# A change to a kernel

A Trainium2 kernel in raw Bass. Each change is traced through the code before it is run; then its result is given, and at the end why.

## The inputs

From the reference program:

~~~python
D_MODEL = 2048
BATCH = 1
SEQ = 256
DEPTH = 2
HEAD_DIM = 64
BLOCK = 128
GROUP_WIDTH = D_MODEL // 4
MIX_WIDTH = 4 * GROUP_WIDTH
ROPE_THETA = 10000.0
NEG_INF = -1e30
LN_EPS = 1e-5
RMS_EPS = 1e-5
A_HEADS = GROUP_WIDTH // HEAD_DIM
A_KV_HEADS = 2
SWA_WINDOW = 128
B_HEADS = GROUP_WIDTH // (2 * HEAD_DIM)
B_VDIM = 2 * HEAD_DIM
C_HEADS = GROUP_WIDTH // HEAD_DIM
DILATION_PAIRS = ((128, 1), (512, 4), (2048, 16))
D_HEADS = GROUP_WIDTH // HEAD_DIM
IDX_HEADS = 8
IDX_DIM = 64
DSA_TOPK_MAX = 256
PEER_HEADS = 8
PEER_TOPK = 16
N_KEYS = 128
N_EXPERTS = N_KEYS * N_KEYS
PEER_QDIM = 256
PEER_HALF = PEER_QDIM // 2
PEER_BLOCK = 128
ALPHA = (2 * DEPTH) ** 0.25
BETA = (8 * DEPTH) ** -0.25
VALUE_SLOTS = (2, 5, 8, 11)
IN_WIDTH = sum(IN_SPLITS)
kernel_name = 'hybrid_headgroup_swa_diff_dilated_dsa_peer_deepnorm'
_drawn_inputs = setup_inputs
def setup_inputs(seed: int = 0) -> dict:
    key = jax.random.key(seed)
    ks = jax.random.split(key, 14)
    f = jnp.float32
    offsets = np.concatenate([[0], np.cumsum(IN_SPLITS)])
    col_scale = np.ones((IN_WIDTH,), np.float32)
    for slot in VALUE_SLOTS:
        col_scale[offsets[slot]:offsets[slot + 1]] = BETA
    x = jax.random.normal(ks[0], (BATCH, SEQ, D_MODEL), f)
    w_in = jax.random.normal(ks[1], (DEPTH, D_MODEL, IN_WIDTH), f) * (D_MODEL ** -0.5) * jnp.asarray(col_scale)
    attn_sinks = 0.5 * jax.random.normal(ks[2], (DEPTH, A_HEADS), f)
    diff_lambda = 0.1 * jax.random.normal(ks[3], (DEPTH, 4, HEAD_DIM), f)
    diff_norm_g = 1.0 + 0.02 * jax.random.normal(ks[4], (DEPTH, B_VDIM), f)
    w_out = jax.random.normal(ks[5], (DEPTH, MIX_WIDTH, D_MODEL), f) * (MIX_WIDTH ** -0.5) * BETA
    ln1_g = 1.0 + 0.02 * jax.random.normal(ks[6], (DEPTH, D_MODEL), f)
    ln1_b = 0.02 * jax.random.normal(ks[7], (DEPTH, D_MODEL), f)
    peer_wq = jax.random.normal(ks[8], (DEPTH, D_MODEL, PEER_HEADS * PEER_QDIM), f) * (D_MODEL ** -0.5)
    peer_keys = jax.random.normal(ks[9], (DEPTH, PEER_HEADS, 2, N_KEYS, PEER_HALF), f) * (PEER_HALF ** -0.5)
    peer_u = jax.random.normal(ks[10], (DEPTH, N_EXPERTS, D_MODEL), f) * (D_MODEL ** -0.5)
    peer_v = jax.random.normal(ks[11], (DEPTH, N_EXPERTS, D_MODEL), f) * BETA * (PEER_HEADS ** -0.5)
    ln2_g = 1.0 + 0.02 * jax.random.normal(ks[12], (DEPTH, D_MODEL), f)
    ln2_b = 0.02 * jax.random.normal(ks[13], (DEPTH, D_MODEL), f)
    return {'x': x, 'w_in': w_in, 'attn_sinks': attn_sinks, 'diff_lambda': diff_lambda,
            'diff_norm_g': diff_norm_g, 'w_out': w_out, 'ln1_g': ln1_g, 'ln1_b': ln1_b,
            'peer_wq': peer_wq, 'peer_keys': peer_keys, 'peer_u': peer_u, 'peer_v': peer_v,
            'ln2_g': ln2_g, 'ln2_b': ln2_b}
def setup_inputs(seed=0):
    import zlib
    import numpy as np
    out = dict(_drawn_inputs(seed))
    spreads = {}
    factors = {'attn_sinks': 8.0, 'diff_lambda': 5.29, 'diff_norm_g': 7.636}
    for name, (base, spread) in spreads.items():
        noise = np.random.default_rng([zlib.crc32(name.encode()), seed]).standard_normal(out[name].shape)
        drawn = base * np.exp(spread * noise) if base else spread * noise
        out[name] = __import__('jax').numpy.asarray(drawn.astype(out[name].dtype))
    for name, factor in factors.items():
        out[name] = (out[name] * factor).astype(out[name].dtype)
    return out
~~~

## The kernel

This version passes the check below. Parts that the changes do not touch are left out, as marked.

~~~python
from contextlib import ExitStack
import math
import numpy as np
import concourse.bass as bass
from concourse import mybir
F32 = mybir.dt.float32
F32R = mybir.dt.float32r
U32 = mybir.dt.uint32
ALU = mybir.AluOpType
ACT = mybir.ActivationFunctionType
AX = mybir.AxisListType.X
P = 128
DEPTH, D, L = 2, 2048, 256
NB = L // P
DC = D // P
W = 512
# ... lines 17 to 20 left out
NRAW, NSPLIT = 4, 4
TINY = 1.2e-38
BODY = 2 * NRAW
# ... lines 24 to 34 left out
NG_IN = 10
KC = HT // W
HPG = DC // KC
NT = NE // P
N_IN, N_OUT, N_WQ, N_U, N_V = NG_IN * HPG, D // W * HPG, D // W * HPG, 2 * NT, 2 * NT
AT_IN = 0
AT_OUT = AT_IN + N_IN
AT_WQ = AT_OUT + N_OUT
AT_U = AT_WQ + N_WQ
AT_V = AT_U + N_U
N_HALVES = AT_V + N_V
# ... lines 46 to 49 left out
AHEAD = NSPLIT - 1
N_WARM = 12
N_SLOTS = AT_OUT + HPG
# ... lines 53 to 106 left out
def build(nc, x_in, x_t_in, w_in, w_out, wq, keys, u_t, v_t, ln, sinks, lamp, subg, layer_consts,
# ... lines 108 to 119 left out
    with ExitStack() as ctx:
# ... lines 121 to 125 left out
        raw = [sb(f"raw{i}", [P, TILE]) for i in range(NRAW)]
# ... lines 127 to 151 left out
        ah = [xh[:, i, :] for i in range(NRAW)]
        al = [xl[:, i, :] for i in range(NRAW)]
# ... lines 154 to 182 left out
        wide_hi, wide_lo = hi + wide[0::2], lo + wide[1::2]
# ... lines 184 to 218 left out
        first_in = [ctx.enter_context(nc.semaphore(f"first_in{i}")) for i in range(NRAW)]
# ... lines 220 to 242 left out
        with nc.Block() as block:
            for layer in range(DEPTH):
                def sem(name):
                    return ctx.enter_context(nc.semaphore(f"{name}_{layer}"))
                raw_in = [sem(f"raw_in{i}") for i in range(NRAW)]
# ... lines 248 to 268 left out
                    s = t[bass.ds(layer, 1)]
                    if len(t.shape) == 2:
                        return s
                    names = [f"d{i}" for i in range(len(t.shape) - 1)]
                    return s.rearrange(f"a {' '.join(names)} -> (a {names[0]}) {' '.join(names[1:])}")
                @block.sync
                def _(sp):
                    if layer == 0:
                        sp.dma_start(ident[:], eye).then_inc(eye_in, 16)
                        for j in range(BODY):
                            cols = slice(j % 2 * HT, (j % 2 + 1) * HT)
                            sp.dma_start(raw[j // 2][:, cols], w_in[0, j // 2][:, cols]).then_inc(first_half_in[j], 16)
                            sp.dma_start(x_t[:, 2 * j:2 * j + 2, :], x_t_in[:, 2 * j:2 * j + 2, :]).then_inc(x_t_in_sem[j], 16)
                    else:
                        sp.wait_ge(prev["prod_done"], NT)
                    def load(src, at, i, j):
                        sp.wait_ge(lo_done, i * BODY + (at + 2 * j + 2 - BODY))
                        sp.dma_start(raw[j][:], src(i * NRAW + j)).then_inc(raw_in[j], 16)
                    def tiles(t):
                        def src(m):
                            return t[bass.ds(layer, 1), bass.ds(m, 1)].rearrange("a b p n -> (a b p) n")
                        return src
                    def stream(t, at, count, lo_i=0):
# ... lines 292 to 297 stand in the diff
                    sp.dma_start(trig.rearrange("p a b c -> p (a b c)"), rope).then_inc(par_in, 16)
                    if layer:
                        sp.wait_ge(ln_root, NB)
                    sp.dma_start(lay_b, layer_consts[bass.ds(layer, 1)].partition_broadcast(P)).then_inc(par_in, 16)
                    def zero(n):
# ... lines 303 to 309 stand in the diff
                    sp.dma_start(bias_dil, masks[2]).then_inc(mask_in, 16)
                    if not layer:
                        sp.wait_ge(zeros_set, 1)
                    with sp.Fori(2, N_IN // BODY) as i:
                        for j in range(NRAW):
                            load(tiles(w_in), AT_IN, i, j)
                            if j % 2:
                                zero((i - 2) * 2 + j // 2)
                    if not layer:
                        sp.dma_start(x[:], x_in).then_inc(x_got, 16)
                        sp.dma_start(iota_k[:], iota.partition_broadcast(P)).then_inc(iota_in, 16)
                    sp.dma_start(cols_1[:], ln_cols[bass.ds(layer, 1), 0].rearrange("a p c n -> (a p) c n")).then_inc(cols_in, 16)
                    stream(w_out, AT_OUT, N_OUT)
                    for i in range(2):
                        for j in range(NRAW):
                            load(tiles(wq), AT_WQ, i, j)
                    sp.wait_ge(half_used, AT_WQ + HPG)
                    sp.dma_start(ln_gb, ln[bass.ds(layer, 1), 0:1].rearrange("a b c n -> (a b) (c n)").partition_broadcast(P)
                                 ).then_inc(ln_in, 16)
                    sp.dma_start(keys_sb, of_layer(keys)).then_inc(keys_in, 16)
                    stream(wq, AT_WQ, N_WQ, 2)
                    stream(u_t, AT_U, N_U)
                    for s in scattered:
                        sp.wait_ge(s, PH * N_SCATTER)
                    def side(m, j, first=False):
                        if not first:
# ... lines 336 to 339 left out
                    for s in gelu_stored:
                        sp.wait_ge(s, 16 * (NT // 2 - 2 * NRAW))
                    for j in range(NRAW):
                        side(j, j, first=True)
                    for j in range(NRAW):
                        load(tiles(v_t), AT_V, 0, j)
# ... lines 346 to 349 left out
                    def second(i):
                        for j in range(NRAW):
                            side(i * NRAW + j, j)
                            load(tiles(v_t), AT_V, i, j)
                    with sp.Fori(1, NT // NRAW - 2) as i:
                        second(i)
                    second(NT // NRAW - 2)
                    sp.dma_start(cols_2[:], ln_cols[bass.ds(layer, 1), 1].rearrange("a p c n -> (a p) c n")).then_inc(cols_in, 16)
                    second(NT // NRAW - 1)
                    if layer + 1 < DEPTH:
                        for j in range(NRAW):
                            sp.wait_ge(lo_done, N_HALVES - BODY + 2 * j + 2)
                            sp.dma_start(raw[j][:], w_in[layer + 1, j]).then_inc(first_in[j], 16)
                @block.tensor
                def _(pe):
                    def turn_step(r, src, k):
# ... lines 366 to 369 left out
                        elif n >= 4:
# ... lines 371 to 373 left out
                        elif r != 1 and k % 2 == 0:
# ... lines 375 to 401 left out
                    def tokens_by_half(n, j, kc, banks, first_c, last_c, width=W, blocks=range(NB), release=True, v=None):
                        v = j % NSPLIT if v is None else v
                        pe.wait_ge(lo_done, n + 1)
                        for c4 in range(KC):
                            c = kc * KC + c4
                            for b in blocks:
                                st_h, st_l = xh[:, c, b * P:(b + 1) * P], xl[:, c, b * P:(b + 1) * P]
                                mh, ml = woven(wide_hi[v], c4, width), woven(wide_lo[v], c4, width)
# ... lines 410 to 422 left out
                    def scores(pair):
# ... lines 424 to 427 left out
                        elif pair[0]:
# ... lines 429 to 481 left out
                    def in_half(n):
# ... lines 483 to 487 left out
                        tokens_by_half(AT_IN + n, kc, kc, [bank[2 * (p % 2)], bank[2 * (p % 2) + 1]], 0, DC - 1,
                                       4 * HD + V_B if p == G_MIX else W)
                    def out_half(g, kc, **only):
                        return tokens_by_half(AT_OUT + g * HPG + kc, kc, kc, [bank[2 * (g % 2)], bank[2 * (g % 2) + 1]], 0, DC - 1,
# ... lines 492 to 498 left out
                    for t in range(N_SLOTS):
# ... lines 500 to 511 left out
                        if t < AT_OUT:
                            in_half(t)
                        else:
                            pe.wait_ge(turn_lo, DC // 2 + t - AT_OUT + 1)
                            if t == AT_OUT:
                                pe.wait_ge(v_stored, NB)
                            out_half(0, t - AT_OUT)
# ... lines 519 to 572 left out
                    def hidden(i, j, first=False):
                        pe.wait_ge(lo_done, i * BODY + (AT_U + j + 1))
                        if j % 2 == 0 and not first:
                            pe.wait_ge(summed, i * NRAW + (j // 2 - 1))
# ... lines 577 to 581 left out
                    for j in range(BODY):
                        pe.wait_ge(keys_stored, 1 if j < 2 else 2 if j < 4 else 8)
                        hidden(0, j, first=j < 4)
                    with pe.Fori(1, N_U // BODY) as i:
                        for j in range(BODY):
                            hidden(i, j)
                    def products(b, j, v, start=False, stop=False, qs=(0, 1)):
                        a_h, a_l = ah[j // 2][:, b * P:(b + 1) * P], al[j // 2][:, b * P:(b + 1) * P]
                        for q in qs:
                            y = bank[4 * b + 2 * (j % 2) + q][:]
                            vh, vl = woven(wide_hi[v], q), woven(wide_lo[v], q)
# ... lines 593 to 596 left out
                    def gather(i, j, start=False):
                        m, half = j // 2, j % 2
                        pe.wait_ge(lo_done, i * BODY + (AT_V + j + 1))
                        if half == 0:
                            pe.wait_ge(al_done, i * NRAW + (m + 1))
# ... lines 602 to 608 left out
                    with pe.Fori(1, N_V // BODY - 1) as i:
                        for j in range(BODY):
                            gather(i, j)
                    for j in range(BODY):
                        pe.wait_ge(lo_done, N_HALVES - BODY + j + 1)
                        if j % 2 == 0:
                            pe.wait_ge(al_done, NT - NRAW + j // 2 + 1)
# ... lines 616 to 626 left out
                def _(act):
# ... lines 628 to 630 left out
                    def split_hi(at, i, j, first=False, to=None):
                        if at == AT_IN and isinstance(i, int) and i == 0:
                            if layer:
                                act.wait_ge(first_in[j // 2], 16)
                            else:
                                act.wait_ge(first_half_in[j], 16)
                            if layer and j < NSPLIT:
                                act.wait_ge(prev["half_used"], N_HALVES - BODY + j + 1)
                        else:
                            act.wait_ge(raw_in[j // 2], i * 16 + at // BODY * 16)
                        if to is None:
                            to = hi[j % NSPLIT]
                        if not first:
                            act.wait_ge(half_used, i * BODY + (at + j + 1 - NSPLIT))
                        half = raw[j // 2][:, (j % 2) * HT:(j % 2 + 1) * HT]
                        act.activation(to[:], half, ACT.Copy).then_inc(hi_done, 1)
                    turns_before = DC // 2 if layer else 0
                    def turn_high(r, k):
# ... lines 649 to 652 left out
                        if r == 1 and k < 4:
                            act.wait_ge(head_out, 2 * k + 2)
                            act.wait_ge(half_used, AT_IN + N_IN - HPG + k + 1)
# ... lines 656 to 686 left out
                    def store_probs(kind, h):
# ... lines 688 to 690 left out
                        elif kind == "C":
# ... lines 692 to 698 left out
                    def store_v(g, at):
                        act.wait_ge(half_used, AT_IN + HPG * (g + 1))
# ... lines 701 to 715 left out
                    def split_query(j):
                        act.wait_ge(half_used, AT_WQ - HPG + j + 1)
                        split_hi(AT_WQ, j // BODY, j % BODY, first=True, to=wide_hi[j % BODY])
# ... lines 719 to 732 left out
                    def root(k, b):
                        act.wait_ge(ln_var, k * NB + b + 1)
                        act.activation(norm[:, b, 2:3], norm[:, b, 1:2], ACT.Sqrt, bias=lay_b[:, 2:3]).then_inc(ln_root, 1)
                    def normalize(k, b, qs):
                        act.wait_ge(ln_factors, k * NB + b + 1)
                        for q in qs:
                            cols = x[:, b, q * W:(q + 1) * W]
                            act.activation(cols, cols, ACT.Identity, bias=norm[:, b, 4:5], scale=norm[:, b, 3:4]).then_inc(normed_act, 1)
                    if layer:
                        act.wait_ge(cleared, layer)
                        split_hi(AT_IN, 0, 0, first=True)
                        split_hi(AT_IN, 0, 1, first=True)
                        root(0, 0)
                        normalize(0, 0, range(D // W))
                        split_hi(AT_IN, 0, 2, first=True)
                        root(0, 1)
                        normalize(0, 1, (0, 2))
                        act.wait_ge(prev["cols_in"], 32)
                    for k in range(DC // 2):
                        if not layer and k < NSPLIT:
                            split_hi(AT_IN, 0, k, first=True)
                        elif layer and k == 1:
# ... lines 755 to 761 stand in the diff
                        act.wait_ge(scored, n + 1)
                        if n >= 4:
                            act.wait_ge(iacc, NB * (n - 3))
                        act.activation(pm[n % 4], bank[4 + n % 2][:, 0:HEAD_COLS], ACT.Relu).then_inc(irelu, 1)
                    def exps(n):
                        kind, h, part = ITEMS[n]
                        for b in range(NB):
                            i = NB * head_item(n) + b
                            cols = pm[n % 4][:, block_cols[b]]
                            act.wait_ge(masked_done, i + 1)
                            act.activation(cols, cols, ACT.Exp, bias=st[:, 0, i:i + 1], scale=-1.0,
                                           accum_out=st[:, 1, i:i + 1]).then_inc(exp_done, 1)
                            if kind == "A":
                                act.activation(small[:, 80 + NB * h + b:81 + NB * h + b], sinks_b[:, h:h + 1], ACT.Exp,
                                               bias=st[:, 0, i:i + 1]).then_inc(sink_exp, 1)
                    def weigh(n):
                        kind, h, part = ITEMS[n]
                        if kind == "B":
                            return
                        act.wait_ge(summed_up, WEIGHTED_NO[kind, h] + 1)
                        for b in range(NB):
                            i = NB * head_item(n) + b
                            cols = pm[n % 4][:, block_cols[b]]
                            act.activation(cols, cols, ACT.Identity, scale=st[:, 2, i:i + 1]).then_inc(weighted, 1)
                    def squares(h):
                        act.wait_ge(head_out, VALUE_NO["B", h] + 1)
                        for b in range(NB):
                            act.activation(ra[b][:, h * 2 * HD:(h + 1) * 2 * HD], mixed_b[:, b, 2 * HD * h:2 * HD * (h + 1)],
# ... lines 790 to 796 stand in the diff
                        for n in ITEM_AT.get(t - 1, ()):
                            if n >= N_INDEX:
                                weigh(n)
                        if t in TURN_AT:
                            kind, h, b = TURN_AT[t]
                            if kind == "rope":
                                store_rope(h, b)
                            else:
                                store_probs(kind, h)
                        if t in MIXED_TURN_AT:
                            turn_high(1, MIXED_TURN_AT.index(t))
                        if t == LAMBDA_AT:
                            act.wait_ge(lam_sum, 2)
                            act.activation(small[:, 2:4], small[:, 0:2], ACT.Exp).then_inc(lam_exp, 1)
                        if t == HPG * (G_BV + 1):
                            store_v(G_BV, V_B)
                        if t == HPG * (G_CV + 1):
                            store_v(G_CV, V_C)
                        if t in SQUARES_AT:
                            squares(SQUARES_AT.index(t))
                        if t == ROOT_AT:
                            act.wait_ge(rms_sum, 8)
                            act.activation(small[:, 48:56], small[:, 40:48], ACT.Sqrt, bias=lay_b[:, 2:3],
# ... lines 820 to 826 left out
                    for m in range(HPG + AHEAD, N_OUT - NSPLIT):
                        split_hi(AT_OUT, m // BODY, m % BODY)
                    act.wait_ge(half_used, AT_OUT + HPG)
                    for m in range(N_OUT - NSPLIT, N_OUT):
                        split_hi(AT_OUT, m // BODY, m % BODY, first=True, to=wide_hi[m % BODY])
# ... lines 832 to 852 left out
                    for m in range(BODY + NSPLIT, N_WQ):
                        split_hi(AT_WQ, m // BODY, m % BODY)
# ... lines 855 to 858 left out
                    for j in range(NSPLIT - 1):
                        split_hi(AT_U, 0, j)
                    store_q_group(3)
                    split_hi(AT_U, 0, NSPLIT - 1)
                    for k in range(8):
                        act.wait_ge(keyed, k + 1)
                        act.activation(key_s[k // 4][:, 4 * (k % 4):4 * (k % 4) + 4, :],
                                       bank[k][:].rearrange("p (a n) -> p a n", a=4), ACT.Copy).then_inc(keys_stored, 1)
                    def take_cross(i, m, rounds, first=False):
                        act.wait_ge(half_used, i * BODY + (AT_U + 2 * m + 2))
                        if not first:
                            act.wait_ge(gelu_stored[m % 2], rounds * 16)
                        act.activation(in_blocks(gelu_out[m % 2][:]), by_block(bank[m % 2][:, L:2 * L]), ACT.Copy).then_inc(crossed, 1)
                    def gelu(i, m):
                        act.wait_ge(summed, i * NRAW + (m + 1))
                        act.activation(gelu_out[m % 2][:], gelu_out[m % 2][:], ACT.Gelu).then_inc(gelu_done, 1)
                        act.wait_ge(gelu_done, i * NRAW + (m + 1))
                        act.dma_start(g_dram[bass.ds(i * NRAW + m, 1)].rearrange("a p t -> (a p) t"), gelu_out[m % 2][:]
                                      ).then_inc(gelu_stored[m % 2], 16)
                    def half_body(i, j, first=False, last=False):
                        if j % 2:
                            take_cross(i, j // 2, i * 2 + j // 2 // 2, first=first and j < 4)
                        ahead = j + NSPLIT
                        if not last or ahead < BODY:
# ... lines 883 to 888 stand in the diff
                            gelu(i, j // 2)
                    def gate_exps(n):
                        top_s = sel[:, 2, n % NB, n // NB * GROUP:(n // NB + 1) * GROUP]
                        act.wait_ge(gate_arg, n + 1)
                        act.activation(top_s, top_s, ACT.Exp).then_inc(gate_exp, 1)
                    for i in range(NB * PH):
                        for j in range(BODY):
                            half_body(i, j, first=(i == 0))
                            if j == BODY - 2 and i % 2:
                                gate_exps(i // 2)
                    with act.Fori(NB * quarter, 4 * quarter - 1) as i:
                        for j in range(BODY):
                            half_body(i, j)
                    def a_high(i, m):
                        act.wait_ge(prod_done, i * NRAW + (m + 1))
# ... lines 904 to 924 stand in the diff
                def _(pool):
                    if not layer:
                        pool.memset(zeros, 0.0).then_inc(zeros_set, 1)
                    for r in range(N_ROPED):
                        for b in range(NB):
                            pool.wait_ge(rope_parts, NB * r + b + 1)
                            if r != G_MIX:
                                pool.tensor_tensor(ra[b], ra[b], rb, ALU.add).then_inc(roped, 1)
                            else:
                                dup = ra[b].rearrange("p (h r e) -> p h r e", r=2, e=HD)
                                cos_part = rb[:, 0:4 * HD].rearrange("p (h e) -> p h e", e=HD)
                                sin_part = rb[:, 4 * HD:8 * HD].rearrange("p (h e) -> p h e", e=HD)
                                pool.tensor_tensor(dup[:, :, 0, :], cos_part, sin_part, ALU.add)
                                pool.tensor_tensor(dup[:, :, 1, :], cos_part, sin_part, ALU.add).then_inc(roped, 1)
                    def scatter(b, h):
                        if h:
                            pool.wait_ge(scattered[b], h * N_SCATTER)
                        for k in range(h * PK, (h + 1) * PK):
                            pool.indirect_dma_start(out=gate_dram[layer].rearrange("i p t -> (i p t)").unsqueeze(1),
                                                    out_offset=bass.IndirectOffsetOnAxis(ap=slots[:, b, k:k + 1], axis=0),
                                                    in_=sel[:, 2, b, k:k + 1], in_offset=None,
                                                    bounds_check=NE * L - 1, compute_op=ALU.add).then_inc(scattered[b], 16)
# ... lines 947 to 956 left out
                def _(dve):
# ... lines 958 to 964 left out
                    def split_lo(at, i, j, v=None):
                        dve.wait_ge(hi_done, i * BODY + (at + j + 1))
                        half = raw[j // 2][:, (j % 2) * HT:(j % 2 + 1) * HT]
                        v = j % NSPLIT if v is None else v
                        dve.tensor_tensor(wide_lo[v][:], half, wide_hi[v][:].bitcast(F32), ALU.subtract).then_inc(lo_done, 1)
                    def turn_low(r, k):
# ... lines 971 to 975 left out
                        elif r == 1 and k < 4:
                            full = mixed_t[:, two, :].rearrange("p a b -> p (a b)")
                        elif r != 1 and k % 2 == 0:
                            full = turn_f[0]
                        elif r != 1:
# ... lines 981 to 989 left out
                    def rotate(r, b):
                        dve.wait_ge(half_used, AT_IN + HPG * (r + 1))
# ... lines 992 to 1031 left out
                    def normalize(b, qs):
                        for q in qs:
                            cols = x[:, b, q * W:(q + 1) * W]
                            dve.tensor_scalar(cols, cols, norm[:, b, 0:1], norm[:, b, 3:4], ALU.subtract, ALU.mult
                                              ).then_inc(normed_dve, 1)
                    if layer:
                        dve.wait_ge(cleared, layer)
                        for b in range(NB):
                            for q in range(D // W):
                                dve.wait_ge(prev["y_done"], b * (D // W) + q + 1)
                                n = moments(b, q, onto_residual(b, q, bank[4 * b + q][:]))
                            spread(b, n)
                            if b == 0:
                                factors(0, 0)
                                split_lo(AT_IN, 0, 0)
                                split_lo(AT_IN, 0, 1)
                        factors(0, 1)
                        normalize(1, (1, 3))
                        dve.wait_ge(prev["cols_in"], 32)
                        dve.wait_ge(prev["ln_in"], 32)
                    norm_1 = 1 if layer else 0
                    for k in range(DC // 2):
                        if k < NSPLIT and not (layer and k < 2):
# ... lines 1055 to 1061 stand in the diff
                        if n < NB * D // W:
                            q, b = n // NB, n % NB
                            cols = x[:, b, q * W:(q + 1) * W]
                            ahead = mark(dve.tensor_tensor(cols, cols, rows[:, 0, q * W:(q + 1) * W], ALU.mult))
                        if n:
                            q, b = (n - 1) // NB, (n - 1) % NB
                            cols = x[:, b, q * W:(q + 1) * W]
                            own(scaled[n - 1])
                            scaled["all"] = mark(dve.tensor_tensor(cols, cols, rows[:, 1, q * W:(q + 1) * W], ALU.add))
                        if n < NB * D // W:
                            scaled[n] = ahead
                    neg_lam = small[:, 5:6]
                    def lambda_sums():
                        mark(dve.tensor_tensor_reduce(out=lamp_b[:, 0:HD], in0=lamp_b[:, 0:HD], in1=lamp_b[:, HD:2 * HD], scale=1.0,
                                                      scalar=0.0, op0=ALU.mult, op1=ALU.add, accum_out=small[:, 0:1]))
                        dve.tensor_tensor_reduce(out=lamp_b[:, 2 * HD:3 * HD], in0=lamp_b[:, 2 * HD:3 * HD], in1=lamp_b[:, 3 * HD:4 * HD],
                                                 scale=1.0, scalar=0.0, op0=ALU.mult, op1=ALU.add,
                                                 accum_out=small[:, 1:2]).then_inc(lam_sum, 2)
                    def head_constants():
                        dve.wait_ge(lam_exp, 1)
                        own(mark(dve.tensor_tensor(small[:, 4:5], small[:, 2:3], small[:, 3:4], ALU.subtract)))
                        own(mark(dve.tensor_tensor(neg_lam, small[:, 4:5], lay_b[:, 0:1], ALU.add)))
                        own(mark(dve.tensor_scalar(neg_lam, neg_lam, -1.0, None, ALU.mult)))
# ... lines 1085 to 1105 left out
                    def top_round(r):
# ... lines 1107 to 1110 left out
                        for b in range(NB):
                            if r == 2 * TOPK // 8:
                                last = dve.tensor_scalar(bias_dsa[b], iscore[b], TAKEN / 2, -NEG, ALU.is_gt, ALU.mult)
                            elif r > 2 * TOPK // 8:
                                last = dve.tensor_tensor(bias_dsa[b], bias_dsa[b], bias_causal[:, L - width[b]:L], ALU.add)
                            elif r % 2 == 0:
# ... lines 1117 to 1122 left out
                    def pm_free(n):
# ... lines 1124 to 1126 left out
                        elif part == 1:
# ... lines 1128 to 1142 left out
                    def row_sums(n):
# ... lines 1144 to 1154 left out
                        first = i - NB
                        own(mark(dve.reciprocal(st[:, 2, first:i + NB], st[:, 1, first:i + NB])))
# ... lines 1157 to 1161 left out
                        for b in range(NB):
                            cols = plus[:, block_cols[b]]
                            dve.scalar_tensor_tensor(out=cols, in0=cols, scalar=st[:, 2, first + b:first + b + 1],
# ... lines 1165 to 1182 left out
                    for t in range(AHEAD, N_SLOTS):
# ... lines 1184 to 1188 left out
                                row_sums(n)
                        if t >= HPG and (t - HPG) % HPG < NB and (t - HPG) // HPG < N_ROPED:
                            rotate((t - HPG) // HPG, (t - HPG) % HPG)
                        for n in ITEM_AT.get(t, ()):
                            if n >= N_INDEX:
                                row_max(n)
                        if t in VALUE_AT:
                            take_out(*VALUE_AT[t])
                        for n in ITEM_AT.get(t - 1, ()):
                            if n < N_INDEX:
                                indexer_add(n)
                        if 0 <= t - TOP_AT < TOP_STEPS:
                            top_round(t - TOP_AT)
                        if layer and t in AFFINE_AT:
                            affine(AFFINE_AT.index(t), ln2_gb)
                        if t == CONSTANTS_AT:
                            head_constants()
                        if t == INDEX_WEIGHTS_AT:
                            indexer_weights()
                            dve.wait_ge(mask_in, 16 * 3)
                        if t == SCALE_AT:
                            rms_scale()
# ... lines 1211 to 1217 stand in the diff
                    if layer:
                        own(scaled["all"])
                    else:
                        dve.wait_ge(x_got, 16)
                    def take_out_group(g, blocks=range(NB)):
                        if g < D // W - 1:
                            dve.wait_ge(half_used, AT_OUT + HPG * (g + 1))
                        n = [onto_residual(b, g, bank[2 * (g % 2) + b][:]) for b in blocks]
                        for b, done in zip(blocks, n):
                            last = moments(b, g, done)
                            if g < 2:
                                dve.sem_inc(out_evac, 1)
                        return last
                    for m in range(HPG + AHEAD, N_OUT - NSPLIT):
                        split_lo(AT_OUT, m // BODY, m % BODY)
                        if m % BODY == NSPLIT - 1 and m < 3 * BODY:
                            take_out_group(m // BODY - 1)
                    for m in range(N_OUT - NSPLIT, N_OUT):
                        split_lo(AT_OUT, m // BODY, m % BODY, v=m % BODY)
                    take_out_group(2)
                    def sum_q_group(g):
                        for j in range(4):
# ... lines 1240 to 1242 left out
                    def add_cross(i, m):
                        dve.wait_ge(crossed, i * NRAW + (m + 1))
                        total = in_blocks(gelu_out[m % 2][:])
                        dve.tensor_tensor(total, by_block(bank[m % 2][:, 0:L]), total, ALU.add).then_inc(summed, 1)
                    def query_low(j):
                        split_lo(AT_WQ, 0, j, v=j)
# ... lines 1249 to 1259 left out
                    dve.wait_ge(half_used, AT_OUT + N_OUT)
# ... lines 1261 to 1272 left out
                    for m in range(BODY, N_WQ):
                        split_lo(AT_WQ, m // BODY, m % BODY)
# ... lines 1275 to 1281 left out
                    for j in range(NSPLIT - 1):
                        split_lo(AT_U, 0, j)
                    sum_q_group(3)
                    split_lo(AT_U, 0, NSPLIT - 1)
                    def step_ahead(i, j, last=False):
                        if j % 2:
                            add_cross(i, j // 2)
                        ahead = j + NSPLIT
                        if last and ahead >= BODY:
                            split_lo(AT_V, 0, ahead % BODY)
                        else:
                            split_lo(AT_U, i + ahead // BODY, ahead % BODY)
# ... lines 1294 to 1312 left out
                    def route_pair(n):
# ... lines 1314 to 1327 left out
                        for t in range(2 * BODY):
# ... lines 1329 to 1335 left out
                            elif t in (2, 3):
# ... lines 1337 to 1343 left out
                            elif t == 4:
# ... lines 1345 to 1347 left out
                            elif t == 5:
# ... lines 1349 to 1353 left out
                            elif t == 6:
# ... lines 1355 to 1360 left out
                            elif t == 7:
# ... lines 1362 to 1367 left out
                            elif t == 8:
# ... lines 1369 to 1373 left out
                            elif t == 9:
# ... lines 1375 to 1378 left out
                            elif t == 10:
# ... lines 1380 to 1383 left out
                            elif t == 11:
# ... lines 1385 to 1387 left out
                            elif t == 12:
# ... lines 1389 to 1391 left out
                            elif t == 13:
                                need(found)
                                gate_weights(n)
                            elif t == 15:
                                gate_sums(n)
                        dve.sem_clear(route_step)
                    def product(i, m, first=False):
                        dve.wait_ge(side_got[m], i * 32 + 32)
                        if not first:
                            dve.wait_ge(al_done, i * NRAW + (m - 1))
                        dve.tensor_tensor(prod[m % 2], gelu_in[m], gate_in[m], ALU.mult).then_inc(prod_done, 1)
                    def a_low(i, m):
                        dve.wait_ge(ah_done, i * NRAW + (m + 1))
                        dve.tensor_tensor(al[m], prod[m % 2], ah[m].bitcast(F32), ALU.subtract).then_inc(al_done, 1)
                    if not layer:
                        dve.wait_ge(iota_in, 16)
                        own(mark(dve.tensor_tensor_reduce(out=cand[:, 0:P], in0=ident[:], in1=iota_k[:], scale=1.0, scalar=0.0,
                                                          op0=ALU.mult, op1=ALU.add, accum_out=token[:, 0:1])))
                        own(mark(dve.tensor_scalar(token[:, 1:2], token[:, 0:1], float(P), None, ALU.add)))
                    for n in range(NB * N_GROUP):
                        route_pair(n)
                    with dve.Fori(NB * PH, 4 * quarter - 1) as i:
                        for j in range(BODY):
                            step_ahead(i, j)
                    for j in range(BODY):
                        if j == BODY - 3:
                            product(0, 0, first=True)
                            product(0, 1, first=True)
# ... lines 1420 to 1426 stand in the diff
                                product(i + (m + 2) // NRAW, (m + 2) % NRAW)
                            if j % 2 == 0 and not (last and m + 1 >= NRAW):
                                a_low(i + (m + 1) // NRAW, (m + 1) % NRAW)
# ... lines 1430 to 1439 stand in the diff
            final = {n: ctx.enter_context(nc.semaphore(f"final_{n}")) for n in (
                "step", "var", "root", "factors", "scaled", "weighted", "stored")}
            finished_dve, finished_pool = (ctx.enter_context(nc.semaphore(n)) for n in ("finished_dve", "finished_pool"))
            side_pieces = {0: (2, 3), 1: ()}
            own_pieces = {b: [q for q in range(D // W) if q not in side_pieces[b]] for b in range(NB)}
            finished_no = {piece: n + 1 for pieces in (own_pieces, side_pieces)
                           for n, piece in enumerate((b, q) for b in range(NB) for q in pieces[b])}
            def columns(b, q):
                return x[:, b, q * W:(q + 1) * W]
            @block.scalar
            def _(act):
                for b in range(NB):
                    act.wait_ge(final["var"], b + 1)
                    act.activation(norm[:, b, 2:3], norm[:, b, 1:2], ACT.Sqrt, bias=lay_b[:, 2:3]).then_inc(final["root"], 1)
                    act.wait_ge(final["factors"], b + 1)
                    for q in side_pieces[b]:
                        act.activation(columns(b, q), columns(b, q), ACT.Identity, bias=norm[:, b, 4:5], scale=norm[:, b, 3:4]
                                       ).then_inc(final["scaled"], 1)
            @block.gpsimd
            def _(pool):
                n = 0
                for b in range(NB):
# ... lines 1462 to 1470 left out
            def _(dve):
# ... lines 1472 to 1504 left out
                early = [centred(0, q) for q in own_pieces[0]]
                factor(0)
                for q, n in zip(own_pieces[0], early):
# ... lines 1508 to 1511 left out
                early = [centred(1, own_pieces[1][0])]
                factor(1)
                for k, q in enumerate(own_pieces[1]):
                    if k + 1 < len(own_pieces[1]):
                        early.append(centred(1, own_pieces[1][k + 1]))
                    finished(1, q, early[k])
# ... lines 1518 to 1548 left out
def kernel(x, w_in, attn_sinks, diff_lambda, diff_norm_g, w_out, ln1_g, ln1_b, peer_wq, peer_keys, peer_u, peer_v,
# ... lines 1550 to 1552 left out
    x, w_in, w_out, peer_wq, peer_keys, peer_u, peer_v = (
        np.asarray(a) for a in (x, w_in, w_out, peer_wq, peer_keys, peer_u, peer_v))
    cuts = np.cumsum(_SPLITS)[:-1]
    aq, ak, av, bq, bk, bv, cq, ck, cv, dq, dk, dv, iq, ik, iw = np.split(w_in, cuts, axis=-1)
    pad = np.zeros((DEPTH, D, NG_IN * W - w_in.shape[-1]), np.float32)
# ... lines 1558 to 1563 left out
    arrays = {
        "x_in": x.reshape(NB, P, D).transpose(1, 0, 2),
        "x_t_in": x.reshape(L, DC, P).transpose(2, 1, 0),
        "w_in": _weave(_row_tiles(w_in_cols)),
# ... lines 1568 to 1592 left out
~~~

## The check

Each version is built for the chip and then run in the instruction-level simulator with its race detector on. The run must end, and the outputs must be finite and agree with the reference within bounds. A version can fail by a data race, a semaphore race, a deadlock, NaN or inf, wrong values, a read of memory that it has not written, or a refusal by the build. The simulator fills memory that was never written with NaN and refuses most reads of bytes that still belong to an earlier tile.

## Change 1, to the kernel above

~~~diff
--- before.py
+++ after.py
@@ -292,6 +292,7 @@
                         with sp.Fori(lo_i, count // BODY) as i:
                             for j in range(NRAW):
                                 load(tiles(t), at, i, j)
+                    load(tiles(w_in), AT_IN, 1, 0)
                     sp.dma_start(sinks_b, sinks[bass.ds(layer, 1)].partition_broadcast(P)).then_inc(par_in, 16)
                     sp.dma_start(lamp_b, lamp[bass.ds(layer, 1)].partition_broadcast(P)).then_inc(par_in, 16)
                     sp.dma_start(subg_b, subg[bass.ds(layer, 1)].partition_broadcast(P)).then_inc(par_in, 16)
@@ -303,7 +304,7 @@
                         tables = gate_dram[layer][bass.ds(n * ZERO_TILES, ZERO_TILES)]
                         rows = tables.rearrange("i p t -> (i p t)").rearrange("(a r c) -> a r c", a=P, c=1024)
                         sp.dma_start(rows, zeros.unsqueeze(1).to_broadcast([P, ZERO_TILES * L // 1024, 1024])).then_inc(zeroed, 16)
-                    for j in range(NRAW):
+                    for j in range(1, NRAW):
                         load(tiles(w_in), AT_IN, 1, j)
                     sp.dma_start(bias_causal, masks[0]).then_inc(mask_in, 16)
                     sp.dma_start(bias_swa, masks[1]).then_inc(mask_in, 16)
@@ -755,7 +756,7 @@
                             split_hi(AT_IN, 0, 3, first=True)
                         turn_high(0, k)
                         ahead = k - 1 if layer else k
-                        if ahead in (4, 5):
+                        if ahead in ((4, 5) if layer else (4, 5, 6)):
                             split_hi(AT_IN, 0, ahead)
                     norm_1 = 1 if layer else 0
                     def relu(n):
@@ -790,7 +791,9 @@
                                            ACT.Square, accum_out=small[:, 40 + NB * h + b:41 + NB * h + b]).then_inc(rms_sum, 1)
                     for t in range(AHEAD, N_SLOTS):
                         n = t + AHEAD
-                        if n < AT_OUT:
+                        if n == 2 * AHEAD and not layer:
+                            pass
+                        elif n < AT_OUT:
                             split_hi(AT_IN, n // BODY, n % BODY)
                         else:
                             split_hi(AT_OUT, (n - AT_OUT) // BODY, (n - AT_OUT) % BODY)
@@ -883,6 +886,8 @@
                             split_hi(AT_U, i + ahead // BODY, ahead % BODY)
                         else:
                             split_hi(AT_V, 0, ahead % BODY)
+                        if last and j == BODY - 2:
+                            a_high(0, 0)
                         if j % 2 == 0 and not (first and j == 0):
                             gelu(i, j // 2 - 1)
                         if last and j == BODY - 1:
@@ -904,21 +909,23 @@
                         act.activation(ah[m], prod[m % 2], ACT.Copy).then_inc(ah_done, 1)
                     for j in range(BODY):
                         half_body(4 * quarter - 1, j, last=True)
-                        if j == BODY - 2:
-                            a_high(0, 0)
-                    def second_body(i, j, last=False):
+                    def second_body(i, j, early=False, last=False):
                         if j % 2 == 0 and not (last and j + 2 >= BODY):
                             act.wait_ge(half_used, i * BODY + (AT_V + j + 4 - BODY))
                             a_high(i + (j // 2 + 1) // NRAW, (j // 2 + 1) % NRAW)
                         ahead = j + NSPLIT
                         if not last:
                             split_hi(AT_V, i + ahead // BODY, ahead % BODY)
-                        elif ahead < BODY:
-                            split_hi(AT_V, i, ahead, first=True, to=wide_hi[ahead])
+                        if early and j >= BODY - 2:
+                            split_hi(AT_V, i + 1, j - 2, first=True, to=wide_hi[j - 2])
+                        if last and j < 2:
+                            split_hi(AT_V, i, 6 + j, first=True, to=wide_hi[6 + j])
                     act.activation(small[:, 48:49], lay_b[:, 2:3], ACT.Sqrt)
-                    with act.Fori(0, N_V // BODY - 1) as i:
+                    with act.Fori(0, N_V // BODY - 2) as i:
                         for j in range(BODY):
                             second_body(i, j)
+                    for j in range(BODY):
+                        second_body(N_V // BODY - 2, j, early=True)
                     for j in range(BODY):
                         second_body(N_V // BODY - 1, j, last=True)
                 @block.gpsimd
@@ -1055,7 +1062,7 @@
                             split_lo(AT_IN, 0, k)
                         turn_low(0, k)
                         ahead = k - 1 if layer else k
-                        if ahead in (4, 5):
+                        if ahead in ((4, 5) if layer else (4, 5, 6)):
                             split_lo(AT_IN, 0, ahead)
                     scaled = {}
                     def affine(n, rows):
@@ -1211,7 +1218,9 @@
                         if t in MIXED_TURN_AT:
                             turn_low(1, MIXED_TURN_AT.index(t))
                         n = t + AHEAD
-                        if n < AT_OUT:
+                        if n == 2 * AHEAD and not layer:
+                            pass
+                        elif n < AT_OUT:
                             split_lo(AT_IN, n // BODY, n % BODY)
                         else:
                             split_lo(AT_OUT, (n - AT_OUT) // BODY, (n - AT_OUT) % BODY)
@@ -1420,7 +1429,7 @@
                         if j == BODY - 1:
                             a_low(0, 0)
                         step_ahead(4 * quarter - 1, j, last=True)
-                    def second_body(i, last=False):
+                    def second_body(i, early=False, last=False):
                         for j in range(BODY):
                             m = j // 2
                             if j % 2 == 0 and not (last and m + 2 >= NRAW):
@@ -1430,10 +1439,13 @@
                             ahead = j + NSPLIT
                             if not last:
                                 split_lo(AT_V, i + ahead // BODY, ahead % BODY)
-                            elif ahead < BODY:
-                                split_lo(AT_V, i, ahead, v=ahead)
-                    with dve.Fori(0, N_V // BODY - 1) as i:
+                            if early and j >= BODY - 2:
+                                split_lo(AT_V, i + 1, j - 2, v=j - 2)
+                            if last and j < 2:
+                                split_lo(AT_V, i, 6 + j, v=6 + j)
+                    with dve.Fori(0, N_V // BODY - 2) as i:
                         second_body(i)
+                    second_body(N_V // BODY - 2, early=True)
                     second_body(N_V // BODY - 1, last=True)
                     own(scaled["all"])
                 prev = {"y_done": y_done, "cols_in": cols_in, "ln_in": ln_in, "prod_done": prod_done, "half_used": half_used}
~~~

### Trace

1. Hunks in order.
- SP: `load(tiles(w_in), AT_IN, 1, 0)` moves ahead of the `par_in` DMAs; the later loop starts at j=1. Touches raw[0], `raw_in[0]`, `lo_done`.
- ACT prologue: layer 0 also splits input half 6 at k=6 (hi[2], `hi_done`).
- ACT slot loop: layer 0 skips n=6.
- ACT `half_body`: `a_high(0, 0)` moves inside, before `gelu` (ah[0], `ah_done`, `prod_done`).
- ACT `second_body`: body 30 is unrolled with `early=True`, splitting halves 4 and 5 of body 31 into wide_hi[4], wide_hi[5]; the last body splits only 6 and 7.
- DVE prologue, slot loop and `second_body`: the same three alterations for `wide_lo` and `lo_done`.
PE is unchanged, and so is the tail of SP.

2. Constants. Each `x_t` load brings two chunks per half, and `out_half` asks one more turn of two chunks per half, so KC=2, HPG=8, HT=1024. N_IN=80, N_OUT=N_WQ=32, and N_U=N_V=256 if NT=128 (N_EXPERTS/128). Then AT_OUT=80, AT_WQ=112, AT_U=144, AT_V=400, N_HALVES=656.

3. Moved load: can SP block the parameters that someone needs first? It waits `lo_done` ≥ 8+0+2-8 = 2. In layer 0 the first two low splits need only loads that SP issues before this wait. In layer 1 they follow `factors(0, 0)`, which needs `root(0, 0)`; that reads the old `lay_b`, whose reload stays behind `sp.wait_ge(ln_root, NB)`. The printed lines leave no cycle. raw[0] is free at 2, since halves 0 and 1 have then been read by both engines. `raw_in[0]` still gets its 16 for i=1 first, matching `i * 16 + at // BODY * 16` = 16.

4. Input half 6. Layer 0 prologue emits 0..3, then 4, 5, 6; the slot loop begins at t=3, n=6, which `n == 2 * AHEAD` skips, then n=7. The order is kept on both engines and no half is lost. `split_hi` waits `half_used` ≥ 6+1-4 = 3, which needs halves 0..2 and the turns for their chunks, all queued before k=6. DVE's wait on `hi_done` 7 carries that release to wide_lo[2]. Layer 1 keeps (4, 5) with n=6 in the loop. This closes, subject to hidden lines 500 to 511.

5. `a_high(0, 0)` before `gelu(31, 2)`. The name is bound before the first call with `last=True`. Is ah[0], chunk 0 of xh, still read by the U matmuls? Just above it in the body, `split_hi(AT_V, 0, 2)` waits `half_used` ≥ 400+2+1-4 = 399, exactly as before the move. Does `prod_done` 1 depend on the delayed gelu? `product(0, 0)` is queued on DVE at j=5, and its side data waits `gelu_stored` ≥ 16*(64-8) on each semaphore, tiles 0..111. Tile 126 is not among them, so no cycle forms.

6. Loop trips in `second_body`. The Fori covers 0..29, then 30, then 31. Body 30, j=0..3 splits (30,4..7); j=4 gives (31,0), j=5 gives (31,1). At j=6, ahead=10 gives (31,2), then the added line gives (31, j-2) = (31,4). At j=7 come (31,3), then (31,5). Body 31 adds 6 and 7. All halves are present, but 4 is issued before 3.

7. `hi_done` under that order: (31,0) makes 649, (31,1) 650, (31,2) 651, (31,4) 652, (31,3) 653, (31,5) 654. DVE's `split_lo(31, 4)` waits 248+400+5 = 653, which includes the high half of both 4 and 3. Its `split_lo(31, 3)` waits 652, already met and ordered by the preceding 653. Deadlock? ACT's (31,3) waits `half_used` 648, needing `lo_done` 648 and `al_done` 124, both produced by DVE before j=6 of body 30. None.

8. `lo_done` has the same order: 651 after (31,2), 652 after (31,4), 653 after (31,3), 654 after (31,5). PE's last loop waits `N_HALVES - BODY + j + 1`, so j=3 waits 652, which (31,4) meets while wide_lo[3] may be unwritten. Is anything else in the way? At j=2 PE also waits `al_done` ≥ 128-4+1+1 = 126, posted by `a_low(31, 1)`, issued on DVE in body 31, after `split_lo(31, 3)`. The Trainium skill calls VectorE strict FIFO and says the next operation does not start until the pipe empties, so by that description this reader is covered. At j=4 `lo_done` 653 also lies after both.

9. The other reader of `lo_done` values here is SP at the end of layer 0:
`sp.wait_ge(lo_done, N_HALVES - BODY + 2 * j + 2)`
`sp.dma_start(raw[j][:], w_in[layer + 1, j]).then_inc(first_in[j], 16)`
j=0 waits 650: halves 0 and 1 done, right. j=1 waits 652, meant to say that (31,2) and (31,3), the two halves of raw[1], have been consumed. Now 652 is (31,2) plus (31,4). DVE's next split, (31,3), still reads `raw[1][:, HT:2*HT]` through `half`.

10. Does another line order that read before the DMA? SP's earlier waits are `lo_done` 650 for j=0 and, in `second(31)`, `load` waits up to 248+400+6+2-8 = 648. The waits of `side` (lines 336 to 339 hidden) precede those loads, whose data (31,3) itself needs. No wait stands between 652 and the DMA. `split_lo(31, 3)` posts 653, which SP does not await for j=1. The ACT read of that half is ordered, through DVE's 653 on `hi_done`; the DVE read is not. So the write of layer 1's weights to raw[1] and DVE's subtraction input are unordered. `layer + 1 < DEPTH` holds in layer 0, so the code runs. j=2 waits 654, by which 4 and 5 are both read; j=3 waits 656. Only raw[1] is hit.

11. wide_hi[4] and wide_hi[5] are written earlier, with `first=True`. What shares their memory stands in the hidden allocation lines, so nothing is claimed.

12. Weighing. The prologue changes and the moved `a_high` close. The swap of (31,3) and (31,4) breaks the counting meaning of `lo_done` 652. PE is saved by `al_done` 126; SP is not saved by anything printed. The missing order holds on every schedule, so the race detector should report the DMA into raw[1] against DVE's read near the end of layer 0, before any output could be compared. The forecast is a data race.

Verdict before the run: it fails with a data race (chance of passing: 5 in 100).

### Result

The version failed with a data race.

~~~text
RaceCondition: Single-core race (core 0)
WRITE(raw1) without proper synchronization with prior op READ(raw1) which is DVE instruction #1797, but this WRITE is only synchronized with DVE instructions through #1796. The current op is SDMA packets on HWDGE queue of SP (qSPDynamicHW) engines 0,1,2,3,4,5,6,7,8,9,10,11,12,13,14,15 (#629 on engine 0).
Prior Instruction I-8938 : DVE TensorTensor wait:S[hi_done_0]>=652 out=[dt.float32r@lo3_set:[[1024, 128], [1, 1024]]] in=[dt.float32@raw1_set+1024:[[2048, 128], [1, 1024]], dt.float32@hi3_set:[[1024, 128], [1, 1024]]] op=AluOpType.subtract  update:S[lo_done_0]++1
Current Instruction I-480 :  SP DMACopy wait:S[lo_done_0]>=652 out=[dt.float32@raw1_set:[[2048, 128], [1, 2048]]] in=[dt.float32@w_in_set+10747904:[[2048, 128], [1, 2048]]] queue=qSPDynamicHW mode=Copy oob_is_err=True cce_op=AluOpType.bypass single_packet=False ant_dge_precooked=True  update:S[first_in1]+=16
~~~

## Trying a fix

Steps 9 and 10 found this fault: the SP copy I-480 into raw1 waits for 652, while DVE #1797 (I-8938, lo3) still reads raw1 and #1796 is half 4. A repair must restore index order in both engines, so that 652 again covers half 3.

~~~diff
--- before.py
+++ after.py
@@ -917,6 +917,7 @@
                         if not last:
                             split_hi(AT_V, i + ahead // BODY, ahead % BODY)
-                        if early and j >= BODY - 2:
-                            split_hi(AT_V, i + 1, j - 2, first=True, to=wide_hi[j - 2])
+                        if early and j == BODY - 1:
+                            for h in (NSPLIT, NSPLIT + 1):
+                                split_hi(AT_V, i + 1, h, first=True, to=wide_hi[h])
                         if last and j < 2:
                             split_hi(AT_V, i, 6 + j, first=True, to=wide_hi[6 + j])
@@ -1440,6 +1441,7 @@
                             if not last:
                                 split_lo(AT_V, i + ahead // BODY, ahead % BODY)
-                            if early and j >= BODY - 2:
-                                split_lo(AT_V, i + 1, j - 2, v=j - 2)
+                            if early and j == BODY - 1:
+                                for h in (NSPLIT, NSPLIT + 1):
+                                    split_lo(AT_V, i + 1, h, v=h)
                             if last and j < 2:
                                 split_lo(AT_V, i, 6 + j, v=6 + j)
~~~

Both engines now issue halves 2, 3, 4, 5 of body 31, so `lo_done` 652 counts both readers of raw[1], and 654 both of raw[2]. Halves 4 and 5 need only `raw_in[2]`, whose load waits for 646, reached before them; no cycle appears. The remaining risk is memory shared with wide_hi[5] or wide_lo[5], and layer 1, which the first fault hid, with its moved load. Passing is likely. Chance of passing: 85 in 100.

The patched version passed the check.

The run confirms that index order on both engines removes the race and that both layers pass in the simulator; the patched version was not run on a chip. This cures the fault, giving up half 4's place ahead of half 3. The forecast's "need only `raw_in[2]`" holds for ACT: DVE waits instead for `hi_done` 653 and 654, which ACT posts after that wait. The try's "must restore index order" is too strict: with change 1's order, SP's wait for j=1 could instead ask for 653 (not run). No run tested the moved load or `a_high` alone.

## Why change 1 failed

A counting wait on increments attached to one engine's compute instructions covers that engine's compute up to the counted increments, not an instruction issued after them; the code and the message bear this out. Before the change, splits in index order 0 to 7 protected the refill.

A chip can be harmed (not run). Half 3's subtraction directly follows the increment. The Trainium skill's fp32 `tensor_tensor` formula gives about (1024+151)/0.96 ≈ 1224 ns, against about 0.6 µs to a HWDGE DMA's first byte, so overwritten weights may be read.

The trace in hindsight. The forecast was right. Step 9 decided it, and step 10 found no other wait; steps 6 and 7 gave the order and the wait that the message prints. Those deciding steps hold.

Step 8's cover for PE leaves out the Trainium skill's qualification that an operation which is not held starts earlier; the failing run reports no PE race but does not settle that reader on a chip. In the patched version the count itself covers half 3 for PE. Steps 4, 10 and 11 rested partly on left-out lines. Step 10's reason for setting aside the waits of `side` does not reach j=3, since half 3 needs no data from the load into `raw[3]`; the message shows that no wait there gave the order. The failing run confirms the missing order on raw[1]; the patched version's pass, with the moved `a_high` and the prologue changes kept, agrees with steps 3 to 5.

To carry over. When a change reorders work that posts a counting semaphore, recount every waiter on it, including the DMA that refills the source buffer at the end of the layer, and ask which instruction now posts each awaited value.
